# A change to a kernel

A Trainium2 kernel in raw Bass. Each change is traced through the code before it is run; then its result is given, and at the end why.

## The inputs

From the reference program:

~~~python
D_MODEL = 1024
BATCH = 1
SEQ = 1024
DEPTH = 2
CHUNK = 64
HEAD_DIM = 64
A_HEADS = 8
A_KV_HEADS = 2
A_GROUP = A_HEADS // A_KV_HEADS
A_WINDOW = 128
A_LEFT_CHUNKS = A_WINDOW // CHUNK - 1
ROPE_THETA = 500000.0
ROT_DIM = HEAD_DIM // 4
B_HEADS = 8
B_LEFT_CHUNKS = 8
MAX_REL = 128
N_REL = 2 * MAX_REL + 1
A_Q = A_HEADS * HEAD_DIM
A_KV = A_KV_HEADS * HEAD_DIM
B_W = B_HEADS * HEAD_DIM
QKV_WIDTH = A_Q + 2 * A_KV + 3 * B_W
MIX_WIDTH = A_Q + B_W
QKV_SPLITS = (A_Q, A_Q + A_KV, A_Q + 2 * A_KV, A_Q + 2 * A_KV + B_W, A_Q + 2 * A_KV + 2 * B_W)
D_FF = 2816
CONV_W = 3
PLE_DIM = 256
EPS = 1e-6
NEG_INF = -1e30
kernel_name = "hybrid_swa_sink_chunk_relpos_convffn_ple"
_drawn_inputs = setup_inputs
def setup_inputs(seed: int = 0) -> dict:
    key = jax.random.key(seed)
    ks = jax.random.split(key, 20)
    f32 = jnp.float32
    nrm = lambda k, shape, scale: jax.random.normal(k, shape, f32) * scale
    gain = lambda k, shape: 1.0 + 0.02 * jax.random.normal(k, shape, f32)
    return {
        "x": nrm(ks[0], (BATCH, SEQ, D_MODEL), 1.0),
        "p": nrm(ks[1], (DEPTH, BATCH, SEQ, PLE_DIM), 1.0),
        "attn_norm": gain(ks[2], (DEPTH, D_MODEL)),
        "w_qkv": nrm(ks[3], (DEPTH, D_MODEL, QKV_WIDTH), D_MODEL ** -0.5),
        "a_q_norm": gain(ks[4], (DEPTH, HEAD_DIM)),
        "a_k_norm": gain(ks[5], (DEPTH, HEAD_DIM)),
        "a_sinks": nrm(ks[6], (DEPTH, A_HEADS), 0.5),
        "b_q_norm": gain(ks[7], (DEPTH, HEAD_DIM)),
        "b_k_norm": gain(ks[8], (DEPTH, HEAD_DIM)),
        "b_rel_bias": nrm(ks[9], (DEPTH, N_REL, B_HEADS), 0.5),
        "w_o": nrm(ks[10], (DEPTH, MIX_WIDTH, D_MODEL), MIX_WIDTH ** -0.5),
        "ffn_norm": gain(ks[11], (DEPTH, D_MODEL)),
        "w_up": nrm(ks[12], (DEPTH, D_MODEL, 2 * D_FF), D_MODEL ** -0.5),
        "conv_w": nrm(ks[13], (DEPTH, CONV_W, 2 * D_FF), CONV_W ** -0.5),
        "conv_b": nrm(ks[14], (DEPTH, 2 * D_FF), 0.02),
        "w_down": nrm(ks[15], (DEPTH, D_FF, D_MODEL), D_FF ** -0.5),
        "ple_norm": gain(ks[16], (DEPTH, D_MODEL)),
        "w_ple_gate": nrm(ks[17], (DEPTH, D_MODEL, D_MODEL), D_MODEL ** -0.5),
        "w_ple_proj": nrm(ks[18], (DEPTH, PLE_DIM, D_MODEL), PLE_DIM ** -0.5),
    }
def setup_inputs(seed=0):
    import zlib
    import numpy as np
    out = dict(_drawn_inputs(seed))
    spreads = {}
    factors = {'attn_norm': 8.0,
     'a_q_norm': 8.0,
     'a_k_norm': 8.0,
     'a_sinks': 8.0,
     'b_q_norm': 8.0,
     'b_k_norm': 8.0,
     'ffn_norm': 3.129,
     'conv_b': 3.12,
     'ple_norm': 47.288}
    for name, (base, spread) in spreads.items():
        noise = np.random.default_rng([zlib.crc32(name.encode()), seed]).standard_normal(out[name].shape)
        drawn = base * np.exp(spread * noise) if base else spread * noise
        out[name] = __import__('jax').numpy.asarray(drawn.astype(out[name].dtype))
    for name, factor in factors.items():
        out[name] = (out[name] * factor).astype(out[name].dtype)
    return out
~~~

## The kernel

This version passes the check below. Parts that the changes do not touch are left out, as marked.

~~~python
import concourse.bass as bass
from concourse import mybir
from contextlib import ExitStack
DEPTH, SEQ, D_MODEL = 2, 1024, 1024
P = 128
TT = SEQ // P
KT = D_MODEL // P
HD = 64
A_HEADS, A_KV, B_HEADS = 8, 2, 8
A_GROUP = A_HEADS // A_KV
A_Q, A_K, A_V = 0, 512, 640
B_Q, B_K, B_V = 768, 1280, 1792
# ... lines 13 to 24 left out
FFN_GROUPS = FT // 2
UNITS = 2 * FFN_GROUPS
# ... lines 27 to 37 left out
LEFT, PARTS = FT // 2, 4 * FFN_GROUPS
D_ORDER = (2, 5, 3, 4, 7, 1, 6)
D_WEIGHTS = {2: ("B11",), 5: ("B22",), 3: ("B12", "B22"), 4: ("B21", "B11"), 7: ("B21", "B22"),
# ... lines 41 to 49 left out
PRODUCTS, COPIES, COMBINED, SUMS = 7 * UNITS - 3, 4 * UNITS - 3, 3 * UNITS, 4 * (UNITS - 1)
# ... lines 51 to 54 left out
RING_AT = {2: 0, 3: 1, 7: 2, 4: 3, 1: 4, 5: 5, 6: 6}
BLOCKS, BLOCK_RING = ("B11", "B12", "B21", "B22"), (6, 3, 7, 4)
FIRST, MIDDLE, LAST = (1, 2, 5, 6, 7, 3), (1, 2, 5, -4, 6, 3, 7), (5, 2, -4, 1, 3, 6, 7, 4)
# ... lines 58 to 65 left out
def products_of(u):
    return BLOCKS if u == 0 else FIRST if u == 1 else LAST if u == UNITS - 1 else MIDDLE
def step_k(n):
    return n if n < KT else SECOND_ORDER[n - KT]
def products_before(u):
    return 7 * u - 4 if u >= 2 else 4 * u
def product_number(u, p):
    if p == 4 and u == 0:
        return products_before(2) - 3
    if p == 4 and u < UNITS - 1:
        u, p = u + 1, -4
    return products_before(u) + products_of(u).index(p) + 1
def copy_number(u, what):
    if u == 1 and what == "before":
        return 3
    order = {BLOCKS: ("own",), FIRST: ("s1", "s5", "s2"), MIDDLE: ("s1", "s5", "before", "s2"),
             LAST: ("s5", "before", "s1", "s2", "own")}[products_of(u)]
    return (4 * (u - 1) if u >= 2 else u) + order.index(what) + 1
# ... lines 84 to 127 left out
def trunk(nc, x, p_cols, w_qkv, w_o, w_up, w_down, w_gate, w_proj, norm_cols, conv_cols,
          a_gains, a_sinks, b_cols, bias_rows, ident_in, cos_in, sin_in, out):
    F, R = mybir.dt.float32, mybir.dt.float32r
# ... lines 131 to 133 left out
    with ctx:
# ... lines 135 to 151 left out
        raw_g = sb("raw_g", [P, KT, 2 * P])
# ... lines 153 to 188 left out
        v_rows = nc.dram_tensor("v_rows", [LEFT, 7, P, HALF], F).ap()
# ... lines 190 to 266 left out
        ps = ctx.enter_context(nc.psum_tensor("ps", [P, 8, HALF], F))
        psf = ps[:, :, :].rearrange("p b n -> p (b n)")
        def conv_at(u, j):
            if u == UNITS - 1:
# ... lines 271 to 291 left out
        def block_split(n, part):
            return ring(BLOCK_RING[n])[:, part, :].rearrange("p (k n) -> p k n", k=4)
        def scaled_tile(t):
            return (hs_two if t >= TT // 2 else hs_one)[:, t % (TT // 2), :]
        def weights(u, name):
            raw = raw_g if u % 2 else raw_a
            rows = slice(0, 4) if name[1] == "1" else slice(4, 8)
            cols = slice(0, P) if name[2] == "1" else slice(P, 2 * P)
            return raw[:, rows, cols]
        def weight_of(u, p):
            if p in (1, 2, 3):
                return weights(u, {1: "B11", 2: "B21", 3: "B22"}[p])
            return weights(u, "B12") if p == 5 else t_sum[:, {6: 0, 7: 1, 4: 2}[p]]
        def wd(name, k):
            n = min(2, LEFT - 2 * k)
            at = {"B11": (4, 5, 6, 7, 0), "B22": (2, 3, 8, 9, 10), "B12": (11, 12, 13, 14, 15)}
            if n == 1:
                return {"B11": wd_main[:, 1, 0:1], "B22": wd_main[:, 1, 1:2],
                        "B12": wd_b[:, 1, 0:1], "B21": wd_b[:, 1, 1:2]}[name]
            if name == "B21":
                return (wd_a[:, 0], wd_a[:, 1], wd_b[:, 0], wd_c[:, 0], wd_c[:, 1])[k]
            return wd_main[:, at[name][k]]
# ... lines 314 to 325 left out
        def ring(p):
            at = RING_AT[p]
            return ring_four[:, at] if at < 4 else ring_three[:, at - 4]
# ... lines 329 to 408 left out
        s_variant_low = sem("variant_low")
        s_u_sum = sem("u_sum")
        s_u_high = sem("u_high")
        s_u_low = sem("u_low")
# ... lines 413 to 445 left out
        wd_loaded = {q: [sem(f"{q}_loaded{k}") for k in range(STEPS_OF)] for q in ("B11", "B12", "B21", "B22")}
# ... lines 447 to 451 left out
        def settled(eng):
            eng.sem_inc(passed[eng], 1)
        block = ctx.enter_context(nc.Block())
        @block.sync
        def _(sp):
# ... lines 457 to 466 left out
            with sp.Fori(0, DEPTH) as L:
# ... lines 468 to 499 left out
                def next_unit(i, c, u):
                    last = product_number(u, 3) if u else len(BLOCKS)
                    sp.wait_ge(s_u_low, L * PRODUCTS + i * (7 * c) + last)
                    load_unit(i, c, u + 2)
                def store_variants(i, c, g):
                    at = v_rows[ds(i * (c // 2) + g, 1)] if c else v_rows[g:g + 1]
                    sp.wait_ge(s_v_sum, L * PARTS + i * (2 * c) + 4 * (g + 1))
                    sp.dma_start(at[:, 0:4].rearrange("a v p n -> p (a v) n"),
                                 c_up[1][:, :, :].rearrange("p j (x n) -> p (j x) n", n=HALF)).then_inc(s_v_stored, 16)
                    sp.dma_start(at[:, 4:6].rearrange("a v p n -> p (a v) n"),
                                 hc_g[:, 1, :].rearrange("p (x n) -> p x n", n=HALF)).then_inc(s_v_stored, 16)
                    sp.dma_start(at[:, 6:7].rearrange("a v p n -> p (a v n)"), hc_g[:, 0, 0:HALF]).then_inc(s_v_stored, 16)
# ... lines 512 to 530 left out
                def batch_done(b):
                    sp.wait_ge(s_d_used, L * 7 * STEPS_OF + (b + 1))
                    settled(sp)
# ... lines 534 to 538 left out
                def last_unit(p):
                    sp.wait_ge(s_u_done, L * PRODUCTS + product_number(UNITS - 1, p))
                    settled(sp)
                sp.wait_ge(s_u_low, L * PRODUCTS + product_number(UNITS - 2, 3))
                settled(sp)
# ... lines 544 to 555 left out
                for b in range(4, BATCHES):
# ... lines 557 to 570 left out
                    if b == 8:
                        sp.wait_ge(s_v_stored, L * (48 * FFN_GROUPS) + 48 * FFN_GROUPS)
                        settled(sp)
                    if 8 <= b < 8 + STEPS_OF:
                        load_down("B12", b - 8)
                    if 14 <= b < 14 + STEPS_OF:
                        load_down("B21", b - 14)
# ... lines 578 to 591 left out
        def _(pool):
# ... lines 593 to 608 left out
            with pool.Fori(0, DEPTH) as L:
                def low(slot, c=0, i=0):
                    pool.wait_ge(s_w_high_ready, L * SLOTS + i * c + (slot + 1))
                    nc.gpsimd.tensor_tensor(w_hl[:, slot % 2, 1, :], w_raw[:, slot % 2, :],
                                            w_hl[:, slot % 2, 0, :].bitcast(F), ALU.subtract) \
# ... lines 614 to 617 left out
                    return nc.gpsimd.tensor_tensor(dst, src, r, ALU.mult)
                def rotate(i, b):
                    nh, t = A_HEADS + A_KV, i * 2 + (b - 4)
                    v = qkv[:, ds(t, 1), 0:nh * HD].rearrange("p a (h d) -> p (a h) d", d=HD)
                    for h0, h1, kind in ((0, A_HEADS, 0), (A_HEADS, nh, 1)):
                        g = gains_a[:, ds(L * 2 + kind, 1), :].to_broadcast([P, h1 - h0, HD])
                        last = nc.gpsimd.tensor_tensor(v[:, h0:h1], v[:, h0:h1], g, ALU.mult)
                    last.then_inc(s_rope_gained, 1)
                    pool.wait_ge(s_rope_gained, L * TT + i * 2 + (b - 3))
                    settled(pool)
                    x1, x2 = v[:, :, 0:8], v[:, :, 8:16]
                    cs, sn = (m[:, ds(t, 1), :].to_broadcast([P, nh, 8]) for m in (cosb, sinb))
                    r = [rope[:, b, k, :].rearrange("p (h d) -> p h d", d=8) for k in range(4)]
                    nc.gpsimd.tensor_tensor(r[0], x1, cs, ALU.mult)
                    nc.gpsimd.tensor_tensor(r[1], x2, sn, ALU.mult)
                    nc.gpsimd.tensor_tensor(r[2], x2, cs, ALU.mult)
                    nc.gpsimd.tensor_tensor(r[3], x1, sn, ALU.mult).then_inc(s_rope_step, 1)
                    pool.wait_ge(s_rope_step, L * 2 * TT + i * 4 + (2 * b - 7 + C_ROPE))
                    settled(pool)
                    nc.gpsimd.tensor_tensor(x1, r[0], r[1], ALU.subtract)
                    nc.gpsimd.tensor_tensor(x2, r[2], r[3], ALU.add).then_inc(s_rope_step, 1)
                low(0)
                with pool.Fori(0, 2) as i:
                    for j in range(4):
                        low(j + 1, 4, i)
                with pool.Fori(2, QCHUNKS) as i:
                    low(1, 4, i)
                    pool.wait_ge(s_qkv_copied, L * QCHUNKS * TT + (2 * TT + C_COPIED))
                    pool.wait_ge(s_rope_step, L * 2 * TT + i * 4 + (C_ROPE - 8))
                    low(2, 4, i)
                    rotate(i, 0)
                    low(3, 4, i)
                    rotate(i, 1)
                    low(4, 4, i)
                pool.wait_ge(s_rope_step, L * 2 * TT + (2 * TT + C_ROPE))
                pool.wait_ge(s_q_rstd_ready, L + 1)
                pool.wait_ge(s_w_used, L * SLOTS + (O0 - 2 + C_USED))
                settled(pool)
                def copies(i, first):
                    for b in range(2):
                        pool.wait_ge(s_fill_ready, L * FILLS + i * 8 + (4 * b + C_FILL - 4))
                        settled(pool)
                        norm_copy(k_nat[:, b], i * 128 + (B_K + b * HD), i * 2 + (B_K // HD + b)) \
                            .then_inc(s_kn_ready, 1)
                        if not first or b:
                            norm_copy(q_nat[:, b], i * 128 + (B_Q + b * HD), i * 2 + (B_Q // HD + b)) \
                                .then_inc(s_qn_ready, 1)
                        if first and b == 0:
                            pool.wait_ge(s_w_used, L * SLOTS + O0 + C_USED)
                        pool.wait_ge(s_head_done, L * 16 + i * 2 + (b + 1))
                        settled(pool)
                        nc.gpsimd.tensor_copy(v_nat[:, b], qkv[:, :, ds(i * 128 + (B_V + b * HD), HD)]) \
                            .then_inc(s_vn_ready, 1)
                copies(0, True)
                with pool.Fori(1, B_HEADS // 2) as i:
                    copies(i, False)
                for hd in range(A_HEADS):
                    before = B_FILLS + fill_number("A", hd - 1) if hd else B_FILLS - 4
                    pool.wait_ge(s_fill_ready, L * FILLS + (before + C_FILL))
                    for x, half, b in fills("A", hd):
                        if half == 0 and x == "k":
                            norm_copy(k_nat[:, b], A_K + b * HD, A_K // HD + b).then_inc(s_kn_ready, 1)
                        elif half == 0:
                            norm_copy(q_nat[:, b], hd * HD, hd).then_inc(s_qn_ready, 1)
                for j in range(7):
                    low(O0 + j + 1)
                def unit(i, c, u, sums_at):
                    order = products_of(u)
                    number = L * SUMS + i * (4 * c) + 4 * (u - 1)
                    done = L * PRODUCTS + i * (7 * c) + products_before(u)
                    b11, b12, b21, b22 = (weights(u, x) for x in ("B11", "B12", "B21", "B22"))
                    def t2():
                        pool.wait_ge(s_u_sum, number + 2)
                        nc.gpsimd.tensor_tensor(weight_of(u, 6), b22, weight_of(u, 5), ALU.subtract).then_inc(s_u_sum, 1)
                    def t4():
                        pool.wait_ge(s_u_sum, number + 3)
# ... lines 694 to 701 stand in the diff
                    pool.wait_ge(s_u_sum, number + 1)
                    nc.gpsimd.tensor_tensor(weight_of(u, 5), b12, b11, ALU.subtract).then_inc(s_u_sum, 1)
                    for n, p in enumerate(order):
# ... lines 705 to 717 stand in the diff
                                            ALU.subtract).then_inc(s_u_low, 1)
                unit(0, 0, 1, (2, 4))
                with pool.Fori(0, U_LOOP) as i:
                    for u in (2, 3):
                        unit(i, 2, u, (2, 4))
                unit(0, 0, UNITS - 2, (2, 4))
                unit(0, 0, UNITS - 1, (0, 3))
                for slot in range(P0, SLOTS):
                    low(slot)
        @block.scalar
        def _(act):
            passed[act] = sem("act_passed")
            act.wait_ge(s_warm_set, 1)
            nc.scalar.sem_inc(s_qkv_copied, C_COPIED)
            def table(function):
                nc.scalar.activation(warm_out[:, :], warm_in[:, :], function)
            act.wait_ge(s_first_loaded, 32)
            with act.Fori(0, DEPTH) as L:
                def high(slot, c=0, i=0):
                    act.wait_ge(raw_loaded[slot % 2], L * RAW_DMAS + i * (8 * c) + 16 * (slot // 2 + 1))
                    act.wait_ge(s_w_used, L * SLOTS + i * c + (slot + 1))
                    nc.scalar.activation(w_hl[:, slot % 2, 0, :], w_raw[:, slot % 2, :], ACT.Copy) \
                        .then_inc(s_w_high_ready, 1)
                def norm_sums(tiles, base):
                    for n, t in enumerate(tiles):
                        if n:
                            act.wait_ge(s_squares, L * 2 * TT + (base + n))
                        nc.scalar.activation(junk[:, 0, :], h[:, t, :], ACT.Square,
                                             accum_out=h_sum[:, t:t + 1]).then_inc(s_squares, 1)
                def norm_root(number, tiles=slice(0, TT)):
                    act.wait_ge(s_mean_ready, L * NORMS + (number + 1))
                    nc.scalar.activation(h_rms[:, tiles], h_mean[:, tiles], ACT.Sqrt).then_inc(s_rms_ready, 1)
                def x_high(first, gain, between={}):
                    for k in range(KT):
                        act.wait_ge(s_xfill, L * XFILLS + (first + k + 1))
                        settled(act)
                        scale = 1.0 if gain is None else ncols[:, ds(L * 3 * KT + (gain * KT + k), 1)]
                        nc.scalar.activation(xT[:, k, 0, :], pair(k), ACT.Copy, scale=scale) \
                            .then_inc(s_xhigh, 1)
                        if k in between:
                            high(between[k])
                table(ACT.Sqrt)
                x_high(0, 0, {1: 0, 5: 1})
                for j in range(TT // 2):
                    act.wait_ge(x_loaded[j], 16)
                act.wait_ge(s_gate_added, L * 2 * TT + C_GATE)
                norm_sums(range(TT // 2), 0)
                norm_root(0)
                act.wait_ge(s_consts_loaded, CONSTS)
                act.wait_ge(s_consts_set, 1)
                act.wait_ge(s_rstd_ready, L * NORMS + 1)
                def qkv_bank(i, ic, t):
                    if t < ROW:
                        act.wait_ge(s_qkv_full, L * QCHUNKS * ROW + i * ROW + (ic * ROW + t + 1))
                    else:
                        act.wait_ge(s_w_used, L * SLOTS + i * 4 + (ic * 4 + 4 + C_USED))
                with act.Fori(0, QCHUNKS - 1) as i:
                    for j in range(3):
                        high(j + 2, 4, i)
                    for t in range(TT):
                        qkv_bank(i, 0, t)
                        settled(act)
                        nc.scalar.activation(qkv[:, t, ds(i * QC, QC)], ps[:, t, 0:QC], ACT.Copy,
                                             scale=h_rstd[:, t:t + 1])
                        act.wait_ge(s_head_sums, L * (QCHUNKS - 1) * TT + i * TT + (t + 1))
                        nc.scalar.activation(sq[:, t % 2, :], ps[:, t, 0:QC], ACT.Square, scale=h_rstd[:, t:t + 1]) \
                            .then_inc(s_qkv_copied, 1)
                    high(5, 4, i)
                act.wait_ge(s_q_mean_ready, L + 1)
                nc.scalar.activation(q_rstd[:, :, :], q_sum[:, :, :], ACT.Sqrt).then_inc(s_q_rms_ready, 1)
                for j in range(3):
                    high(O0 - 2 + j)
                table(ACT.Exp)
                for t in range(TT):
                    qkv_bank(0, QCHUNKS - 1, t)
                    nc.scalar.activation(qkv[:, t, QKV - QC:], ps[:, t, 0:QC], ACT.Copy, scale=h_rstd[:, t:t + 1]) \
                        .then_inc(s_qkv_copied, 1)
                def attend(kind, heads, i, ibase, ic, fbase, fc, first, last):
# ... lines 796 to 799 left out
                    def fill_high(hd, f, start=False):
# ... lines 801 to 803 left out
                        settled(act)
# ... lines 805 to 875 left out
                def unit_high(i, c, u, n):
                    p = products_of(u)[n]
                    v, q = (u - 1, 4) if p < 0 else (u, p)
                    at = ring(q)
                    if q in (1, 2, 3):
                        act.wait_ge(u_loaded[u % 2], L * (16 * UNITS) + i * (16 * c) + 32 * (u // 2 + 1))
                    else:
                        act.wait_ge(s_u_sum, L * SUMS + i * (4 * c) + 4 * (v - 1) + {7: 1, 5: 2, 6: 3, 4: 4}[q])
                    if v > 1 or q == 4:
                        act.wait_ge(s_u_done, L * PRODUCTS + i * (7 * c) + product_number(v - 1, q))
                    elif q in BLOCK_RING:
                        act.wait_ge(s_u_done, L * PRODUCTS + (BLOCKS_DONE if q == 7 else ROWS_ONE_DONE))
# ... lines 888 to 891 left out
                    nc.scalar.activation(at[:, 0, :].rearrange("p (k n) -> p k n", k=4), weight_of(v, q), ACT.Copy) \
                        .then_inc(s_u_high, 1)
                def block_high(n):
                    q = BLOCK_RING[n]
                    act.wait_ge(u_loaded[0], L * (16 * UNITS) + 32)
# ... lines 897 to 900 left out
                    nc.scalar.activation(block_split(n, 0), weights(0, BLOCKS[n]), ACT.Copy).then_inc(s_u_high, 1)
# ... lines 902 to 907 left out
                def step_high(n):
# ... lines 909 to 911 left out
                    settled(act)
# ... lines 913 to 936 left out
                def variant_high(name, half):
# ... lines 938 to 940 left out
                    if name == "S4":
                        act.wait_ge(s_variant_low, L * 8 + LOW_ORDER.index(("S1", 1)) + 1)
                    if name == "S2":
                        act.wait_ge(s_u_done, L * PRODUCTS + ROWS_ONE_DONE)
# ... lines 945 to 947 left out
                def keep(i, c, u, what, p, follows, free):
                    act.wait_ge(s_u_done, L * PRODUCTS + i * (7 * c) + product_number(u, p))
# ... lines 950 to 959 left out
                def copy_c21(i, c, u):
                    act.wait_ge(s_u_done, L * PRODUCTS + i * (7 * c) + product_number(u, 4))
                    if u >= 2:
                        act.wait_ge(s_conv_done, L * (2 * UNITS) + i * (2 * c) + tap_number(u - 2, 0))
                    nc.scalar.activation(c_up[u % 2][:, 0, HALF:], bank_of(u, 4), ACT.Copy).then_inc(s_kept, 1)
                def tap(i, c, u, j):
# ... lines 966 to 968 left out
                    else:
                        act.wait_ge(s_combined, L * COMBINED + i * (3 * c) + combined_number(u, "C11"))
                        what = (u, "own") if u in (0, UNITS - 1) else (u + 1, "before")
                        act.wait_ge(s_kept, L * COPIES + i * (4 * c) + copy_number(*what))
                    if u == UNITS - 1:
# ... lines 974 to 978 left out
                    elif u or not j:
                        prior = (u - 1, 0) if u % 2 else (u, 1)
                        act.wait_ge(s_conv_done, L * (2 * UNITS) + i * (2 * c) + tap_number(*prior))
                    settled(act)
# ... lines 983 to 985 left out
                def silu(i, c, u, j):
                    if u % 2:
                        act.wait_ge(s_conv_done, L * (2 * UNITS) + i * (2 * c) + tap_number(u, j))
                        if 1 < u < UNITS - 1 and j:
# ... lines 990 to 1013 left out
                def bd_high(b):
                    p, k = batch_product(b), b % STEPS_OF
                    if len(D_WEIGHTS[p]) == 1:
# ... lines 1017 to 1019 left out
                        else:
                            act.wait_ge(s_u_done, L * PRODUCTS + product_number(UNITS - 1, (3, 6, 4)[b]))
# ... lines 1022 to 1033 left out
                act.wait_ge(s_u_done, L * PRODUCTS + HALF_ONE_DONE)
# ... lines 1035 to 1041 left out
                act.wait_ge(s_u_done, L * PRODUCTS + BLOCKS_DONE)
# ... lines 1043 to 1059 left out
                unit(0, 0, UNITS - 2)
                last = UNITS - 1
# ... lines 1062 to 1121 left out
        def _(dve):
# ... lines 1123 to 1133 left out
            with dve.Fori(0, DEPTH) as L:
# ... lines 1135 to 1161 left out
                def x_low(first, gain):
                    for k in range(KT):
                        dve.wait_ge(s_xhigh, L * XFILLS + (first + k + 1))
                        scale = 1.0 if gain is None else ncols[:, ds(L * 3 * KT + (gain * KT + k), 1)]
                        nc.vector.scalar_tensor_tensor(out=xT[:, k, 1, :], in0=pair(k), scalar=scale,
                                                       in1=xT[:, k, 0, :].bitcast(F), op0=ALU.mult,
                                                       op1=ALU.subtract).then_inc(s_xlow, 1)
# ... lines 1169 to 1202 left out
                def attend(kind, heads, i, ibase, ic, fbase, fc, first, last, part=None):
# ... lines 1204 to 1207 left out
                    def fill_low(hd, f, start=False):
# ... lines 1209 to 1218 left out
                        nc.vector.scalar_tensor_tensor(out=dst, in0=src, scalar=col, in1=top.bitcast(F),
                                                       op0=ALU.mult, op1=ALU.subtract).then_inc(s_fill_low, 1)
                    def item(n):
                        return L * ITEMS + i * ic + (ibase + n + 1)
                    def add_bias(n):
# ... lines 1224 to 1231 left out
                        settled(dve)
# ... lines 1233 to 1282 left out
                        for n in range(lead_t):
                            copy_p(n)
                        if kind == "A":
                            for f in range(2):
                                fill_low(1, f)
                    for n in range(0, n_items, span):
                        t, hd = n % TT, n // TT
                        if kind == "B" and t == 0 and (hd or not first):
                            finish(hd - 1)
                        if kind == "A":
                            for m in within(n + lead_s):
                                add_bias(m)
                        for x in fills_behind(kind, heads, n - span):
                            fill_low(*x)
                        if kind == "B":
                            for m in within(n + lead_s):
                                add_bias(m)
                        for m in within(n + lead_t):
                            copy_p(m)
                        if kind == "B" and last and n == n_items - 2:
                            dve.wait_ge(s_p_ready, item(n_items - 1))
                            attend("A", A_HEADS, 0, B_ITEMS, 0, B_FILLS, 0, True, True, "lead")
                        if kind == "A" and t == 0 and hd:
                            finish(hd - 1)
                        if kind == "A" and t == 4:
                            dve.wait_ge(s_scores_biased, item(hd * TT + TT - 1))
                            nc.vector.tensor_scalar(sink_e[:, hd % 2, :], neg_max[:, hd % 2, :], sink_g[:, hd:hd + 1],
                                                    None, ALU.add).then_inc(s_den_part, 1)
                    if last and kind == "B":
                        dve.wait_ge(s_pt_full, L * ITEMS + B_ITEMS)
                        for n in range(4):
                            done = nc.vector.memset(buffer(probs, "A", n)[:, 0:HD], 0.0)
                        done.then_inc(s_probs_zeroed, 1)
                    if last:
                        finish(heads - 1)
                attend("B", 2, 0, 0, 0, 0, 0, True, False)
                with dve.Fori(0, B_HEADS // 2 - 2) as i:
                    attend("B", 2, i, 2 * TT, 2 * TT, 8, 8, False, False)
                attend("B", 2, 0, B_ITEMS - 2 * TT, 0, B_FILLS - 8, 0, False, True)
                attend("A", A_HEADS, 0, B_ITEMS, 0, B_FILLS, 0, True, True)
                x_low(KT, None)
                def add_row(i, t):
                    if t < ROW:
                        dve.wait_ge(s_wo_full, L * 2 * ROW + i * ROW + (t + 1))
                    else:
                        dve.wait_ge(s_w_used, L * SLOTS + i * 4 + (O0 + 4 + C_USED))
                    hc = h[:, t, i * HALF:(i + 1) * HALF]
                    nc.vector.tensor_tensor(hc, ps[:, t, :], hc, ALU.add).then_inc(s_wo_added, 1)
                def scale_tiles(tiles):
                    for t in tiles:
                        nc.vector.tensor_scalar(scaled_tile(t), h[:, t, :], h_rstd[:, t:t + 1], None, ALU.mult) \
                            .then_inc(s_hs_ready, 1)
                def step_low(n):
                    dve.wait_ge(s_xraw, L * XSTEPS + (n + 1))
                    xh, xl = step_variant(n)
                    nc.vector.tensor_tensor(xl, step_raw(n), xh.bitcast(F), ALU.subtract).then_inc(s_xlow, 1)
                def variant_sum(name, half):
                    k = slice(2 * half, 2 * half + 2)
                    if name == "S3":
                        dve.wait_ge(s_xraw, L * XSTEPS + (KT + 4 * half + 2))
                        one, other, op = quarter("A11", 2 * half), quarter("A21", 2 * half), ALU.subtract
                    elif name == "S1":
                        dve.wait_ge(s_xraw, L * XSTEPS + (KT + 4 * half + 4))
                        dve.wait_ge(s_h_spilled_late, L * (8 * TT) + 8 * TT)
                        one, other, op = quarter("A21", 2 * half), quarter("A22", 2 * half), ALU.add
                    elif name == "S2":
                        dve.wait_ge(s_variant_sum, L * 8 + SUM_ORDER.index(("S1", half)) + 1)
                        dve.wait_ge(s_u_done, L * PRODUCTS + ROWS_ONE_DONE)
                        one, other, op = sum_of("S1")[:, k], quarter("A11", 2 * half), ALU.subtract
                    else:
                        dve.wait_ge(s_variant_sum, L * 8 + SUM_ORDER.index(("S2", half)) + 1)
                        one, other, op = quarter("A12", 2 * half), sum_of("S2")[:, k], ALU.subtract
                    nc.vector.tensor_tensor(sum_of(name)[:, k], one, other, op).then_inc(s_variant_sum, 1)
                def variant_low(name, half):
                    dve.wait_ge(s_variant_high, L * 8 + HIGH_ORDER.index((name, half)) + 1)
# ... lines 1358 to 1363 stand in the diff
                    add_row(1, t)
                dve.wait_ge(s_squares, L * 2 * TT + TT)
                norm_factors(1, 2, slice(0, TT // 2))
                dve.wait_ge(s_rstd_ready, L * NORMS + 2)
                scale_tiles(HS_VECTOR[:2])
                step_low(0)
                step_low(1)
                add_row(1, 4)
                step_low(2)
                add_row(1, 5)
                step_low(3)
                add_row(1, 6)
                add_row(1, 7)
                dve.wait_ge(s_squares, L * 2 * TT + (TT // 2 + TT))
                norm_factors(2, 3, slice(TT // 2, TT))
                dve.wait_ge(s_rstd_ready, L * NORMS + 3)
                scale_tiles(HS_VECTOR[2:4])
                step_low(4)
                dve.wait_ge(s_u_low, L * PRODUCTS + 2)
                for n in range(2, 4):
                    dve.wait_ge(s_u_high, L * PRODUCTS + n + 1)
                    nc.vector.tensor_tensor(block_split(n, 1), weights(0, BLOCKS[n]), block_split(n, 0).bitcast(F),
                                            ALU.subtract).then_inc(s_u_low, 1)
                step_low(5)
                scale_tiles(HS_VECTOR[4:])
                for n in range(6, XSTEPS):
                    step_low(n)
                    if n == 10:
                        variant_sum("S3", 0)
                    if n == 12:
                        variant_sum("S1", 0)
                    if n == 14:
                        variant_sum("S3", 1)
                variant_sum("S2", 0)
                variant_sum("S1", 1)
# ... lines 1399 to 1411 stand in the diff
                    dve.wait_ge(s_u_done, L * PRODUCTS + i * (7 * c) + product_number(u, p))
                    dve.wait_ge(s_kept, L * COPIES + i * (4 * c) + copy_number(u, part))
                    nc.vector.tensor_tensor(into, bank_of(u, p), kept[:, ("s1", "s2", "s5").index(part), :],
                                            ALU.add).then_inc(s_combined, 1)
                def c11(i, c, u):
                    if u % 2 and u > 1:
                        dve.wait_ge(s_v_stored, L * (48 * FFN_GROUPS) + i * (24 * c) + 48 * (u // 2))
                    combine(i, c, u, "C11", 2, "s1", c_up[u % 2][:, 0, 0:HALF])
                def c12(i, c, u):
                    combine(i, c, u, "C12", 3, "s2", c_up[u % 2][:, 1, 0:HALF])
                def c22(i, c, u):
                    combine(i, c, u, "C22", 7, "s5", c_up[u % 2][:, 1, HALF:])
                def conv(i, c, u, j):
                    m = i * (c // 2) + (u // 2 + j * LEFT + u % 2 * FT)
                    src, at = c_up[u % 2][:, j, :], conv_at(u, j)
                    dst = at if u % 2 else hc_a[:, j, :]
                    number = L * (2 * UNITS) + i * (2 * c) + tap_number(u, j)
                    dve.wait_ge(s_tap, number)
                    nc.vector.scalar_tensor_tensor(
                        out=at[:, 1:], in0=src[:, :SEQ - 1], scalar=ccols[:, ds(L * (8 * FT) + m + 2 * FT, 1)],
                        in1=at[:, 1:], op0=ALU.mult, op1=ALU.add).then_inc(s_conv_mid, 1)
                    if u >= 2 and u % 2 == 0:
                        dve.wait_ge(s_gated, L * PAIRS + i * c + gate_number(u - 2, j))
                    dve.wait_ge(s_conv_mid, number)
                    if u % 2 == 0:
                        nc.vector.tensor_copy(dst[:, 0:2], at[:, 0:2])
                    nc.vector.scalar_tensor_tensor(
                        out=dst[:, 2:], in0=src[:, :SEQ - 2], scalar=ccols[:, ds(L * (8 * FT) + m, 1)],
                        in1=at[:, 2:], op0=ALU.mult, op1=ALU.add).then_inc(s_conv_done, 1)
                def gate(i, c, u, j):
                    if u % 2:
                        dve.wait_ge(s_silu_done, L * PAIRS + i * c + gate_number(u, j))
                        nc.vector.tensor_tensor(hc_g[:, j, :], hc_a[:, j, :], hc_g[:, j, :], ALU.mult) \
                            .then_inc(s_gated, 1)
                def act_sums(i, c, u):
                    if u % 2:
                        done, at = L * PARTS + i * (2 * c) + 4 * (u // 2), c_up[1]
                        dve.wait_ge(s_gated, L * PAIRS + i * c + gate_number(u, 0))
                        dve.wait_ge(s_conv_done, L * (2 * UNITS) + i * (2 * c) + tap_number(u, 0))
                        nc.vector.tensor_tensor(at[:, 0, :], hc_g[:, 0, :], hc_g[:, 1, :], ALU.add).then_inc(s_v_sum, 1)
                        nc.vector.tensor_tensor(at[:, 1, 0:HALF], hc_g[:, 0, 0:HALF], hc_g[:, 1, HALF:], ALU.add) \
                            .then_inc(s_v_sum, 1)
                        nc.vector.tensor_tensor(at[:, 1, HALF:], hc_g[:, 0, HALF:], hc_g[:, 0, 0:HALF], ALU.subtract) \
                            .then_inc(s_v_sum, 1)
                        dve.wait_ge(s_v_sum, done + 3)
                        nc.vector.tensor_tensor(hc_g[:, 1, 0:HALF], hc_g[:, 1, 0:HALF], hc_g[:, 1, HALF:], ALU.subtract) \
                            .then_inc(s_v_sum, 1)
                def unit(i, c, u):
                    conv(i, c, u - 1, 1)
                    c11(i, c, u)
                    gate(i, c, u - 1, 1)
                    conv(i, c, u - 1, 0)
                    c12(i, c, u)
                    gate(i, c, u - 1, 0)
                    c22(i, c, u)
                    act_sums(i, c, u - 1)
                def bd_sum(b):
                    p, k = batch_product(b), b % STEPS_OF
                    if len(D_WEIGHTS[p]) == 2:
                        one, other = D_WEIGHTS[p]
                        dve.wait_ge(wd_loaded[one][k], L * 16 + 16)
                        dve.wait_ge(wd_loaded[other][k], L * 16 + 16)
                        dve.wait_ge(s_d_used, L * 7 * STEPS_OF + (b - 3 + 1))
                        nc.vector.tensor_tensor(bd_part(b, 1, True), wd(one, k), wd(other, k),
                                                ALU.subtract if p in D_MINUS else ALU.add).then_inc(s_bd_sum, 1)
                def ad_low(b):
                    dve.wait_ge(s_ad_high, L * 7 * STEPS_OF + (b + 1))
                    nc.vector.tensor_tensor(ad_part(b, 1), ad_part(b, 1, True), ad_part(b, 0).bitcast(F),
                                            ALU.subtract).then_inc(s_ad_low, 1)
                def bd_low(b):
                    dve.wait_ge(s_bd_high, L * 7 * STEPS_OF + (b + 1))
                    nc.vector.tensor_tensor(bd_part(b, 1), weight_source(b), bd_part(b, 0).bitcast(F),
                                            ALU.subtract).then_inc(s_bd_low, 1)
                def add_product(n, t):
                    p = D_ORDER[n]
                    if t < 3:
# ... lines 1488 to 1490 left out
                    for name, sign in D_TARGETS[p]:
# ... lines 1492 to 1498 left out
                        nc.vector.tensor_tensor(hc, hc, d_bank(n, t), ALU.add if sign > 0 else ALU.subtract) \
# ... lines 1500 to 1508 left out
                unit(0, 0, UNITS - 2)
                last = UNITS - 1
# ... lines 1511 to 1516 left out
                for b in range(BATCHES):
# ... lines 1518 to 1537 left out
                    if b == 36:
                        for k in range(2):
                            dve.wait_ge(s_p_high, L * 2 + k + 1)
                            nc.vector.tensor_tensor(pT[:, k, 1, :], pT_raw[:, k, :], pT[:, k, 0, :].bitcast(F),
                                                    ALU.subtract).then_inc(s_p_low, 1)
# ... lines 1543 to 1558 left out
        def _(pe):
# ... lines 1560 to 1563 left out
            with pe.Fori(0, DEPTH) as L:
                def slot_ready(slot, c=0, i=0):
                    pe.wait_ge(s_w_low_ready, L * SLOTS + i * c + (slot + 1 + C_LOW))
                def transpose_x(first, source, free=None, ready=None):
                    def one(t, k):
                        return nc.tensor.transpose(pair(k)[:, t * P:(t + 1) * P], source(t, k), ident[:, :])
                    early = TT - 2 if ready is not None else 0
                    for t in range(early):
# ... lines 1572 to 1574 left out
                    for k in range(KT):
# ... lines 1576 to 1579 left out
                        for t in range(early if k < 4 else 0, TT):
                            if early and k == 0:
# ... lines 1582 to 1610 left out
                def attend(kind, heads, i, ibase, ic, fbase, fc, first, last, part=None):
# ... lines 1612 to 1615 left out
                    def fill(hd, f, start=False):
# ... lines 1617 to 1636 left out
                        for t in range(4):
                            done = nc.tensor.transpose(fill_bank(kind, hd, f, start)[:, t * P:(t + 1) * P],
                                                       src[:, 4 * half + t].rearrange("p a d -> p (a d)"), ident[:, :])
                        done.then_inc(s_fill_ready, 1)
                    def item(n):
                        return L * ITEMS + i * ic + (ibase + n + 1)
                    def score(n):
# ... lines 1644 to 1655 left out
                        for c in range(0, keys, HALF):
                            w = min(HALF, keys - c)
                            for part in range(2):
                                done = nc.tensor.matmul(score_bank(kind, n)[:, c:c + w],
# ... lines 1660 to 1662 left out
                        done.then_inc(s_scores_ready, 1)
# ... lines 1664 to 1674 left out
                    def transpose_p(n):
# ... lines 1676 to 1680 left out
                        for j, _ in key_tiles(kind, n % TT):
                            c = j * P + pt_bank(kind, n) * HALF + (n % 2 * 256 if kind == "A" else 0)
                            done = nc.tensor.transpose(psf[:, c:c + P],
                                                       buffer(probs, kind, n)[:, j * P:(j + 1) * P], ident[:, :])
                        done.then_inc(s_pt_full, 1)
                    def values(n):
# ... lines 1687 to 1693 left out
                        for j, kt in tiles:
# ... lines 1695 to 1698 left out
                            done = nc.tensor.matmul(ps[:, 6 + hd % 2, t * HD:(t + 1) * HD],
                                                    buffer(probsT, kind, n)[:, j * P:(j + 1) * P], v,
                                                    start=j == tiles[0][0], stop=j == tiles[-1][0])
                        done.then_inc(s_pv_done, 1)
# ... lines 1703 to 1711 left out
                    if first:
                        if kind == "A":
# ... lines 1714 to 1716 left out
                            settled(pe)
                        for n in range(lead_t):
                            transpose_p(n)
                    for n in range(0, n_items, span):
# ... lines 1721 to 1725 left out
                        if kind == "B" and last and n == n_items - 2:
                            pe.wait_ge(s_scores_biased, item(n_items - 1))
                            settled(pe)
# ... lines 1729 to 1749 left out
                def step_fill(n):
# ... lines 1751 to 1759 left out
                    for t in range(4):
                        done = nc.tensor.transpose(ps[:, n % 4, t * P:(t + 1) * P],
                                                   scaled_tile(n // KT * 4 + t)[:, step_k(n) * P:(step_k(n) + 1) * P],
                                                   ident[:, :])
                    done.then_inc(s_xfill, 1)
                def step_products(n):
                    half, k = n // KT, step_k(n)
                    if k in (0, 4) and half == 0:
                        pe.wait_ge(s_u_low, L * PRODUCTS + (2 if k == 0 else 4))
# ... lines 1769 to 1771 left out
                    at = [ring(BLOCK_RING[k // 4 * 2 + j])[:, :, k % 4 * P:(k % 4 + 1) * P] for j in range(2)]
                    banks = [ps[:, 4 + 2 * half + j, :] for j in range(2)]
                    pe.wait_ge(s_xhigh, L * XFILLS + (2 * KT + n + 1))
                    for j in range(2):
                        nc.tensor.matmul(banks[j], at[j][:, 0], xh, start=k == 0, stop=False)
                        nc.tensor.matmul(banks[j], at[j][:, 1], xh, start=False, stop=False)
                    pe.wait_ge(s_xlow, L * XFILLS + (2 * KT + n + 1))
                    for j in range(2):
                        done = nc.tensor.matmul(banks[j], at[j][:, 0], xl, start=False, stop=k == KT - 1)
                        if n == XSTEPS - 1 and j == 0:
                            done.then_inc(s_u_done, 1)
                    if n in (KT - 1, KT + 5, XSTEPS - 1):
                        done.then_inc(s_u_done, 1)
# ... lines 1785 to 1808 left out
                def unit(i, c, u):
                    for n, p in enumerate(products_of(u)):
                        v, q = (u - 1, 4) if p < 0 else (u, p)
                        pe.wait_ge(s_u_low, L * PRODUCTS + i * (7 * c) + (products_before(u) + n + 1))
# ... lines 1813 to 1827 left out
                        xs, at, dst = variant(operand[q]), ring(q), bank_of(v, q)
                        for k in range(4):
                            if k % 2 == 0 and u == 1 and operand[q] in MADE:
                                pe.wait_ge(s_variant_low, L * 8 + LOW_ORDER.index((operand[q], k // 2)) + 1)
                            wh, wl = (at[:, x, k * P:(k + 1) * P] for x in range(2))
# ... lines 1833 to 1837 left out
                def down(b):
                    n, k = b // STEPS_OF, b % STEPS_OF
                    tiles = batch_tiles(b)[1]
                    if b == 0:
                        pe.wait_ge(s_kept, L * COPIES + copy_number(UNITS - 1, "before"))
                        pe.wait_ge(s_combined, L * COMBINED + combined_number(UNITS - 2, "C22"))
                        pe.wait_ge(s_conv_done, L * (2 * UNITS) + tap_number(UNITS - 2, 0))
                    if b == STEPS_OF:
                        pe.wait_ge(s_kept, L * COPIES + copy_number(UNITS - 1, "own"))
                        pe.wait_ge(s_combined, L * COMBINED + combined_number(UNITS - 1, "C22"))
# ... lines 1848 to 1866 left out
                unit(0, 0, UNITS - 2)
                unit(0, 0, UNITS - 1)
# ... lines 1869 to 1930 left out
~~~

## The check

Each version is built for the chip and then run in the instruction-level simulator with its race detector on. The run must end, and the outputs must be finite and agree with the reference within bounds. A version can fail by a data race, a semaphore race, a deadlock, NaN or inf, wrong values, a read of memory that it has not written, or a refusal by the build. The simulator fills memory that was never written with NaN and refuses most reads of bytes that still belong to an earlier tile.

## Change 1, to the kernel above

~~~diff
--- before.py
+++ after.py
@@ -694,8 +694,18 @@
                         if u > 1:
                             pool.wait_ge(s_u_low, L * PRODUCTS + i * (7 * c) + product_number(u - 1, 4))
                         nc.gpsimd.tensor_tensor(weight_of(u, 4), b21, weight_of(u, 6), ALU.subtract).then_inc(s_u_sum, 1)
+                    def low_part(n, p):
+                        at = ring(abs(p))
+                        pool.wait_ge(s_u_high, done + (n + 1))
+                        nc.gpsimd.tensor_tensor(at[:, 1, :].rearrange("p (k n) -> p k n", k=4),
+                                                weight_of(u - 1 if p < 0 else u, abs(p)),
+                                                at[:, 0, :].bitcast(F).rearrange("p (k n) -> p k n", k=4),
+                                                ALU.subtract).then_inc(s_u_low, 1)
                     pool.wait_ge(u_loaded[u % 2], L * (16 * UNITS) + i * (16 * c) + 32 * (u // 2 + 1))
                     pool.wait_ge(s_u_low, done)
+                    early = 0 if u in (1, UNITS - 1) else 2
+                    for n in range(early):
+                        low_part(n, order[n])
                     if u == 1:
                         pool.wait_ge(s_hs_ready, L * len(HS_VECTOR) + len(HS_VECTOR))
                     nc.gpsimd.tensor_tensor(weight_of(u, 7), b22, b12, ALU.subtract).then_inc(s_u_sum, 1)
@@ -705,13 +715,13 @@
                         if n == sums_at[0]:
                             t2()
                         if n == sums_at[1]:
+                            if u == 1:
+                                pool.wait_ge(s_variant_low, L * 8 + 8)
                             t4()
-                        at = ring(abs(p))
-                        pool.wait_ge(s_u_high, done + (n + 1))
-                        nc.gpsimd.tensor_tensor(at[:, 1, :].rearrange("p (k n) -> p k n", k=4),
-                                                weight_of(u - 1 if p < 0 else u, abs(p)),
-                                                at[:, 0, :].bitcast(F).rearrange("p (k n) -> p k n", k=4),
-                                                ALU.subtract).then_inc(s_u_low, 1)
+                        if u == 1 and n >= 3:
+                            continue
+                        if n >= early:
+                            low_part(n, p)
                 for n in range(2):
                     pool.wait_ge(s_u_high, L * PRODUCTS + n + 1)
                     nc.gpsimd.tensor_tensor(block_split(n, 1), weights(0, BLOCKS[n]), block_split(n, 0).bitcast(F),
@@ -1358,6 +1368,14 @@
                     k = slice(2 * half, 2 * half + 2)
                     nc.vector.tensor_tensor(variant(name)[:, 1, k], sum_of(name)[:, k],
                                             variant(name)[:, 0, k].bitcast(F), ALU.subtract).then_inc(s_variant_low, 1)
+                def split_low(n):
+                    p = products_of(1)[n]
+                    at = ring(p)
+                    dve.wait_ge(s_u_low, L * PRODUCTS + (products_before(1) + n))
+                    dve.wait_ge(s_u_high, L * PRODUCTS + (products_before(1) + n + 1))
+                    nc.vector.tensor_tensor(at[:, 1, :].rearrange("p (k n) -> p k n", k=4), weight_of(1, p),
+                                            at[:, 0, :].bitcast(F).rearrange("p (k n) -> p k n", k=4),
+                                            ALU.subtract).then_inc(s_u_low, 1)
                 for t in range(TT):
                     add_row(0, t)
                 for t in range(TT // 2):
@@ -1399,13 +1417,16 @@
                 variant_sum("S2", 1)
                 variant_low("S1", 0)
                 variant_low("S1", 1)
+                split_low(3)
                 variant_sum("S4", 0)
                 variant_sum("S4", 1)
                 dve.wait_ge(s_variant_sum, L * 8 + 8)
                 variant_low("S2", 0)
                 variant_low("S2", 1)
+                split_low(4)
                 variant_low("S3", 0)
                 variant_low("S3", 1)
+                split_low(5)
                 variant_low("S4", 0)
                 variant_low("S4", 1)
                 def combine(i, c, u, what, p, part, into):
~~~

### Trace

1. The hunks in order.
 - Pool `unit`: the low-half subtract becomes `low_part(n, p)`. It touches `ring(...)[:, 1]`, `s_u_high` and `s_u_low`. For middle units `early = 2`, so two low parts precede the sums.
 - Pool loop: for `u == 1` a wait `s_variant_low >= L*8 + 8` precedes `t4()`, and the low parts with `n >= 3` are skipped.
 - DVE: new `split_low(n)`, reading `weight_of(1, p)` and `ring(p)[:, 0]`, writing `ring(p)[:, 1]`, waiting on `s_u_low` and `s_u_high`, incrementing `s_u_low`.
 - DVE schedule: `split_low(3)`, `(4)` and `(5)` are placed between the variant lows.

2. Count of `s_u_low` for L = 0. Pool splits blocks 0 and 1, giving 2. DVE waits for 2 and gives 3 and 4. Pool unit 1 has `done = products_before(1) = 4`. `FIRST = (1, 2, 5, 6, 7, 3)`, so Pool gives 5, 6, 7 for products 1, 2, 5. `split_low(3)` waits for 4 + 3 = 7 and gives 8 (product 6); `split_low(4)` waits for 8 and gives 9 (product 7); `split_low(5)` waits for 9 and gives 10 (product 3). Pool unit 2 starts with `pool.wait_ge(s_u_low, done)`, done = 14 - 4 = 10. Could Pool and DVE increments meet the same value in either order? No: each handover waits for the other engine's last count. The total is unchanged.

3. Operands of `split_low`. Product 6 is `t_sum[:, 0]`, written by Pool's `t2()` at n = 2 before the increment to 7, and the ACT high half waits for `s_u_sum` 3. Product 7 is `t_sum[:, 1]`, the first Pool sum. Product 3 is `weights(1, "B22")` in `raw_g`, whose load Pool and ACT have waited for. The high halves are ordered by `s_u_high` 8, 9, 10. Both inputs are SBUF on all 128 partitions, the same kind of operands DVE already takes in its split of blocks 2 and 3, and start quadrants match. The writes close.

4. Is the old content of the ring still being read by PE? Rings 6 and 3 held blocks 0 and 1; rings 7 and 4 held blocks 2 and 3. ACT waits for `BLOCKS_DONE if q == 7 else ROWS_ONE_DONE` before each high half. DVE waits for that high half, so its low write is behind the same PE completion.

5. Can `split_low` close a cycle? `split_low(3)` stands after `variant_low("S1", 1)` and before `variant_sum("S4", 0)`. If ACT issued `variant_high("S4", ...)` before `unit_high` of n = 3, ACT would wait for a sum that DVE has not reached. ACT's interleaving there is in left-out lines 1035 to 1059, and lines 888 to 891 in `unit_high` are left out too. The printed waits for n = 3 are `s_u_sum` 3 and `ROWS_ONE_DONE`; neither needs S4. For n = 4 they are `s_u_sum` 1 and the four blocks; for n = 5 `u_loaded[1]` and `ROWS_ONE_DONE`. None needs unit 1's t4. No cycle in printed lines.

6. Pool's new wait for `s_variant_low` 8. It is met by `variant_low("S4", 1)`, after `split_low(5)`. DVE needs from Pool only the count 7 and sums 1 to 3, all issued before that wait. The fourth sum of unit 1 is needed by product -4, which `FIRST` lacks; it appears first in unit 2 at index 3. No cycle is printed here.

7. Early low parts in unit 2. `MIDDLE = (1, 2, 5, -4, 6, 3, 7)`. `low_part(0, 1)` and `low_part(1, 2)` wait for `s_u_high` 11 and 12. Their ACT waits are `u_loaded[0]` and PE's unit 1 products 1 and 2, not unit 2 sums. They read B11 and B21; the sum that overwrites B12 still comes after `b22 - b12`. Then n = 2 runs `t2()` and gives 13, n = 3 gives 14, and at n = 4 `t4()` waits for `product_number(1, 4)` = 10 + 3 + 1 = 14. Already met. The middle trips u = 2, 3 add 14 per iteration on both sides. `UNITS - 2` is the same shape; `UNITS - 1` has early = 0 and keeps the old order.

8. Which waits relied on Pool issuing all of unit 1's lows? Formerly Pool ran t4 at n = 4, then low(4), then low(5), the increment to 10. So `s_u_low >= 10` implied that t4 lay earlier on Pool. SP uses exactly this count:
 `last = product_number(u, 3) if u else len(BLOCKS)`
 `sp.wait_ge(s_u_low, L * PRODUCTS + i * (7 * c) + last)`
 `load_unit(i, c, u + 2)`
 For u = 1, `last` = 4 + 5 + 1 = 10, and the load is unit 3.

9. Where does unit 3 land? `raw = raw_g if u % 2 else raw_a`, so units 1 and 3 share `raw_g`. t4 of unit 1 is `tensor_tensor(weight_of(u, 4), b21, weight_of(u, 6), ALU.subtract)` with `b21 = weights(1, "B21")` = `raw_g[:, 4:8, 0:P]`. Now the increment to 10 comes from DVE's `split_low(5)`, and t4 waits for `s_variant_low` 8, raised by `variant_low("S4", 0)` and `("S4", 1)`, both issued later on DVE. Does anything in the chain to 10 contain t4? `split_low(5)` waits for `s_u_low` 9 and `s_u_high` 10; these rest on Pool's count 7, sums 1 to 3 and PE block products. None waits for `s_u_sum` 4.

10. Could another SP wait cover it? `next_unit` has only the `s_u_low` wait. For middle units that count suffices, since product 3 at index 5 follows t4 at index 4 on Pool; it is the guard for the `raw_g` reads. The body of `load_unit` and SP's call order (lines 468 to 499 and 512 to 530) are left out, so an additional guard there cannot be excluded. On the printed lines the DMA write of unit 3's B21 region and Pool's read of unit 1's B21 are unordered. The Trainium skill's page "DMA: Bandwidth & Descriptors" says that semaphore waits happen on the issuing sequencer before dispatch; nothing later holds the DMA back until t4 has read.

11. Other readers of `raw_g` from unit 1: the low of product 2 (B21) precedes count 7; B22 is read by `split_low(5)` itself, whose completion gives 10; B11 and B12 are read before count 7. Only t4 escapes. In unit 2, t2's rewrite of `t_sum[:, 0]` follows t4 on Pool, and `s_u_low` 10 covers DVE's read of it.

12. Weighing. Counts, ring reuse and new operands close. The fault is that t4 of unit 1 no longer precedes the tenth `s_u_low`, which releases the reload of `raw_g`. Every schedule lacks this ordering, even if bytes happen to survive. A cycle through ACT's unseen order is the lesser possibility. The forecast is a data race between SP's load of unit 3 and Pool's t4 read of B21.

Verdict before the run: it fails with a data race (chance of passing: 24 in 100).

### Result

The version failed with a data race.

~~~text
RaceCondition: Single-core race (core 0)
READ(raw_g) without proper synchronization with prior op WRITE(raw_g) that updates u_loaded1 to 48, but this READ only waited on u_loaded1 >= 32. The prior op is SDMA packets on HWDGE queue of SP (qSPDynamicHW) engines 0,1,2,3,4,5,6,7,8,9,10,11,12,13,14,15 (#74 on engine 0).
Prior Instruction I-358 :  SP DMACopy out=[dt.float32@raw_g_set:[[2048, 128], [256, 8], [1, 128]], R64[SP_bcreg0_lo:SP_bcreg0_hi]] in=[dt.float32@in_w_up_set:R[SP_tmp_356][[5632, 128], [720896, 8], [1, 128]], R64[SP_bcreg0_lo:SP_bcreg0_hi]] queue=qSPDynamicHW mode=Copy oob_is_err=True cce_op=AluOpType.bypass single_packet=False ant_dge_precooked=True  update:S[u_loaded1]+=16
Current Instruction I-1322 :  PL TensorTensor wait:S[u_sum]>=R[Pool_tmp_1319] out=[dt.float32@t_sum_set+1024:[[1536, 128], [1, 512]]] in=[dt.float32@raw_g_set+1024:[[2048, 128], [256, 4], [1, 128]], dt.float32@t_sum_set:[[1536, 128], [1, 512]]] op=AluOpType.subtract  update:S[u_sum]++1
~~~

## Trying a fix

Steps 9 and 10 found it: I-1322 is unit 1's `t4()` reading B21 at `raw_g` offset 1024; I-358 is SP's first write of unit 3, which raises `u_loaded1` to 48. SP must also wait for unit 1's fourth `s_u_sum`.

~~~diff
--- before.py
+++ after.py
@@ -501,4 +501,6 @@
                     last = product_number(u, 3) if u else len(BLOCKS)
                     sp.wait_ge(s_u_low, L * PRODUCTS + i * (7 * c) + last)
+                    if u == 1:
+                        sp.wait_ge(s_u_sum, L * SUMS + 4)
                     load_unit(i, c, u + 2)
                 def store_variants(i, c, g):
~~~

The fourth increment of `s_u_sum` is t4's own completion, so the unit 3 load now follows its read of B21. Later units keep t4 before product 3's low part on Pool. The new risk is a cycle: t4 waits for `s_variant_low` 8, and SP might still owe something needed for it in left-out lines. The printed chain to S4 needs no unit 3 load, so a pass is likely; a second hidden race is the remaining risk. Chance of passing: 84 in 100.

The patched version passed the check.

The pass confirms that holding SP's unit 3 load until the fourth `s_u_sum` closes the race and that no deadlock follows; the patched version was not run on a chip. The patch cures the fault and keeps every line of the change. Because t4 waits for `s_variant_low` 8, the load now also comes after DVE's S4 lows. Moving `split_low(5)` behind those lows, with a wait for that sum, is another place to mend, untested.

## Why change 1 failed

The reload of `raw_g` must be ordered after every read of the old unit. In the version that failed this rests on SP's `sp.wait_ge(s_u_low, ...)`, its only printed guard before `load_unit`. Before the change, Pool's program order kept it: `t4()` ran at n = 4, ahead of the low part at n = 5 that raised 10.

A chip could be harmed. The code puts no order between load and read, so unit 1's fourth sum may take unit 3's weights. How often is not run.

The trace in hindsight. Steps 8 and 9 decided it, and both hold. Step 10 left open whether unseen SP lines add a guard; the message settles that none orders this load. Step 5 rested on ACT's left-out order. The patched version passes with the same split positions, so the feared cycle does not occur there, nor does SP's added wait close one.

To carry over. When the instruction that raises a buffer-releasing count moves to another engine, list every read of that buffer which the old engine's program order placed before the count, and check that each still precedes it or is covered by another wait ahead of the reload.
